# A change to a kernel

A Trainium2 kernel in raw Bass. Each change is traced through the code before it is run; then its result is given, and at the end why.

## The inputs

From the reference program:

~~~python
D_MODEL = 1024
BATCH = 1
SEQ = 512
DEPTH = 1
N_Q_HEADS = 16
N_KV_HEADS = 2
HEAD_DIM = 64
Q_GROUP = N_Q_HEADS // N_KV_HEADS
WINDOW = 128
BLOCK = 128
ATTN_W = N_Q_HEADS * HEAD_DIM
KV_W = N_KV_HEADS * HEAD_DIM
N_BUCKETS = 32
MAX_DISTANCE = 128
LRU_W = D_MODEL
LRU_BLOCKS = 8
LRU_BW = LRU_W // LRU_BLOCKS
CONV_W = 4
LRU_C = 8.0
N_EXPERTS = 16
N_GROUPS = 4
EXPERTS_PER_GROUP = N_EXPERTS // N_GROUPS
TOP_K = 2
EXPERT_FF = 512
ALPHA = (2 * DEPTH) ** 0.25
BETA = (8 * DEPTH) ** -0.25
LN_EPS = 1e-5
IN_SPLITS = (ATTN_W, KV_W, KV_W, LRU_W, LRU_W, D_MODEL, D_MODEL)
IN_W = sum(IN_SPLITS)
kernel_name = "hybrid_swa_rglru_grouped_moe_deepnorm_adaln"
~~~

The reference program's inputs, by name, type and shape:

~~~text
x: float32 [1, 512, 1024]
c: float32 [1, 1024]
ada_w: float32 [1, 1024, 6144]
ada_b: float32 [1, 6144]
w_in: float32 [1, 1024, 5376]
attn_sink: float32 [1, 16]
rel_bias: float32 [32, 16]
conv_w: float32 [1, 4, 1024]
conv_b: float32 [1, 1024]
lru_wa: float32 [1, 8, 128, 128]
lru_ba: float32 [1, 1024]
lru_wx: float32 [1, 8, 128, 128]
lru_bx: float32 [1, 1024]
lru_lambda: float32 [1, 1024]
w_out: float32 [1, 1024, 1024]
ln1_g: float32 [1, 1024]
ln1_b: float32 [1, 1024]
router_w: float32 [1024, 16]
router_b: float32 [16]
moe_w_gate: float32 [1, 16, 1024, 512]
moe_w_up: float32 [1, 16, 1024, 512]
moe_w_down: float32 [1, 16, 512, 1024]
ln2_g: float32 [1, 1024]
ln2_b: float32 [1, 1024]
~~~

## The kernel

This version passes the check below. Parts that the changes do not touch are left out, as marked.

~~~python
import math
from contextlib import ExitStack
import numpy as np
import concourse.bass as bass
from concourse import mybir
ALU = mybir.AluOpType
ACT = mybir.ActivationFunctionType
AX = mybir.AxisListType
F32 = mybir.dt.float32
F32R = mybir.dt.float32r
I32 = mybir.dt.int32
U32 = mybir.dt.uint32
P = 128
D = 1024
KT = D // P
T = 512
NT = T // P
NQ, HD = 16, 64
WIN = 128
NBUCKET, MAXDIST = 32, 128
NE, GRP, EPG = 16, 4, 4
FF = 512
FT = FF // P
ALPHA = 2 ** 0.25
EPS = 1e-5
LRU_C = 8.0
MASKED = -1e30
COL_Q, COL_K, COL_V, COL_LX = 0, 1024, 1152, 1280
COL_LG, COL_GA, COL_GB = 2304, 3328, 4352
TILES = ([("k", 0, COL_K), ("v", 0, COL_V)]
         + [("lx", i, COL_LX + P * i) for i in range(KT)]
         + [("q", i, COL_Q + P * i) for i in range(KT)]
         + [("lg", i, COL_LG + P * i) for i in range(KT)]
         + [("gb", i, COL_GB + P * i) for i in range(KT)]
         + [("ga", i, COL_GA + P * i) for i in range(KT)])
NPROJ = len(TILES)
AT = {(kind, i): s for s, (kind, i, _) in enumerate(TILES)}
NSLOT = NPROJ + 1
SPLITS = ([[s + 2] for s in range(39)] + [[41, 42], [43, 44], [45, 46], [47, 48], [49]])
NU = 16
START = [13 + (3 * n) // 2 for n in range(NU)]
UNIT_AT = {s: n for n, s in enumerate(START)}
NA2 = 16
A2_BUFS = 3
A2_AT = [2 + n // 2 for n in range(NA2 // 2)]
A2_BUF = [n % 3 for n in range(NA2 // 2)] + [2, 0, 1, 0, 1, 0, 2, 0]
A2_ROUND = [A2_BUF[:n].count(b) for n, b in enumerate(A2_BUF)]
A2_DVE = [4 + m for m in range(8)]
A2_SUM = [9, 12]
SUB = 32
NOVER = 31
NBLK = NE + NOVER
TCOL = NBLK + 5
NSLOTS = 3
C_ID, C_LOW, C_HOT, C_TOK, C_EXP, C_LT, C_GT, C_COLG, C_SEL, C_END = 0, 128, 256, 640, 644, 660, 676, 692, 693, 709
C_IOTA, C_ROW, C_FLIP = C_END, C_END + 64, C_END + 64 + P
FIRST, MORE, LAST, NUM = 0, NE, 2 * NE, 3 * NE
def constants():
    c = np.zeros((P, C_END + 64 + 2 * P), np.float32)
    c[:, C_ID:C_ID + P] = np.eye(P)
    c[:, C_LOW:C_LOW + P] = np.triu(np.ones((P, P)), 1)
    dist = np.arange(383) - 127
    exact = NBUCKET // 2
    d = np.maximum(dist, 0)
    df = np.maximum(d, 1).astype(np.float32)
    large = exact + (np.log(df / exact) / math.log(MAXDIST / exact) * (NBUCKET - exact)).astype(np.int32)
    bucket = np.where(d < exact, d, np.minimum(large, NBUCKET - 1))
    for j in range(383):
        if 0 <= dist[j] < WIN:
            c[bucket[j], C_HOT + j] = 1.0
        else:
            c[NBUCKET, C_HOT + j] = MASKED
    c[NBUCKET, C_HOT + 383] = MASKED
# ... lines 74 to 83 left out
def hybrid_layer(nc, x, c, ada_w, ada_b, w_in, attn_sink, rel_bias, conv_w, conv_b, lru_wa, lru_ba,
                 lru_wx, lru_bx, lru_lambda, w_out, ln1_g, ln1_b, router_w, router_b, moe_w_gate,
                 moe_w_up, moe_w_down, ln2_g, ln2_b, consts, out):
    def dram(name, shape, dt=F32):
        return nc.dram_tensor(name, shape, dt, kind="Internal").ap()
# ... lines 89 to 93 left out
    with ctx:
        base = 16512
        top = [base]
        def region(nbytes):
            at = top[0]
            top[0] += nbytes
            assert top[0] <= 229344, top[0]
            return at
        def at(offset, name, shape, dt=F32):
            size = 4 * int(np.prod(shape[1:]))
            assert offset + size <= 229344, name
            return nc.alloc_sbuf_tensor_at(name, shape, dt, offset=offset), offset + size
        KB = 1024
        R_S = region(5 * KB + 768)
        R_A = region(16 * KB)
        R_B = region(16 * KB)
        R_W = region(36 * KB)
        R_Q = region(16 * KB)
        R_U = region(32 * KB)
        R_Y = region(16 * KB)
        R_Z = region(32 * KB)
        R_T = region(38 * KB)
        def small(name, shape, dt=F32):
            t, end = at(small.at, name, shape, dt)
            small.at = (end + 31) // 32 * 32
            assert small.at <= R_A
            return t
        small.at = R_S
        cst = small("cst", [P, C_END])
        ident = cst[:, C_ID:C_ID + P]
        ones = small("ones", [P, P])
        pcol = small("pcol", [P, 64])
        k8 = small("k8", [P, KT])
# ... lines 127 to 199 left out
        assert o <= R_T + 8 * KB
        ada2 = [at(R_Z + 8 * KB * i, f"ada2_{i}", [P, 2 * D])[0] for i in range(A2_BUFS)]
        adab2, _ = at(R_Z + 24 * KB, "adab2", [P, 2, 512])
        mod2row, _ = at(R_Z + 28 * KB, "mod2row", [P, 2, 512])
        ln1row, _ = at(R_T + 12 * KB, "ln1row", [P, 2, 512])
        zrow, _ = at(R_Z, "zrow", [P, D])
# ... lines 206 to 217 left out
        def route(name, shape, dt=F32):
            t, route.at = at(route.at, name, shape, dt)
            route.at = (route.at + 31) // 32 * 32
            return t
# ... lines 222 to 284 left out
        psum = ctx.enter_context(nc.psum_tensor("psum", [P, 8, 512], F32))
        bank = [psum[:, i, :] for i in range(8)]
        scores = psum[:, 2:4, :].rearrange("p a (b s) -> p a b s", b=2)
        ptps = psum[:, 4:6, :].rearrange("p a (b h q) -> p a b h q", b=2, h=2)
        XB = (1, 2, 3, 5)
        def sem(name):
            return ctx.enter_context(nc.semaphore(name))
# ... lines 292 to 309 left out
        names = """setup_done pcol_ps bvec_ps xT_ps u_even u_odd mod1_ps mod1_sb u_hi u_lo split_hi split_lo proj_ps evac
            pcol_sb exp_small dve_order c_done bvec_sb conv_done lr_ps li_ps er_done ti_done
            ix_done ta_done m2_done sqrt_done h_done sc_ps mod1_row logit_done exp_done pt_ps pt_sb o_ps pn_done
            ya_done sq_done g_arg g_tanh gelu_done yb_done y_done y_hi y_lo ada2_used ada2_acc
            mod2_raw mod2_row wout_ps ln_sqrt_in ln_sqrt x1_done u2_done u2T_ps u2T_sb part_ps part_sb logits_ps
            rt_exp_in rt_exp m_done pos_ps ctrl_done pool_went pe_went y_zero z_done idx_ready onehots idx_ps slotw wcol_ps
            fin_z fin_s fin_sqrt xT_m_ps xgs_rdy xs_rdy gu_ps silu_done h_done_m
            hT_ps hT_sb d_ps y_ev fin_n fin_out v_ps v_sb idn_done pool_in t_done""".split()
        S = {n: sem(n) for n in names}
# ... lines 319 to 326 left out
        def load_gate_up(sp, e, slot, half):
            ks = slice(4 * half, 4 * half + 4)
            for m, v in enumerate((wg_v, wu_v)):
                sp.dma_start(wgu[slot][m][:, ks, :], v[e][:, ks, :]).then_inc(gu_in[slot][half], 16)
        def load_down(sp, e, slot):
            for half in range(2):
                sp.dma_start(wdn[slot][:, 2 * half:2 * half + 2, :], wd_v[e][:, half, :, :]).then_inc(dn_in[slot], 16)
        @block.sync
        def _(sp):
# ... lines 336 to 340 left out
            def load_tile(t):
                if t >= 3:
                    sp.wait_ge(S["split_lo"], t - 2)
                if t < NPROJ:
                    col = TILES[t][2]
                    sp.dma_start(raw[t % 3][:, :].rearrange("p (k n) -> p k n", k=KT),
                                 w_in_v[:, :, col:col + P]).then_inc(raw_in[t % 3], 16)
                else:
                    k = t - NPROJ
                    sp.dma_start(raw[t % 3][:, :], w_out[0, k * P:(k + 1) * P, :]).then_inc(raw_in[t % 3], 16)
            for t in range(3):
                load_tile(t)
            sp.wait_ge(S["bvec_sb"], 1)
            sp.dma_start(bias_vec_d, bvec[:, :]).then_inc(bias_dma, 16)
            sp.wait_ge(bias_dma, 16)
            def load_bias(hg):
                if hg >= 2:
                    sp.wait_ge(S["logit_done"], 4 * (hg - 1))
                for par in range(2):
                    src = bass.AP(bias_vec_d.tensor, (4 * hg + par) * 384, [[1, P], [2 * 384, 2], [1, 256]])
                    sp.dma_start(bias[hg % 2][:, par, :, :], src).then_inc(bias_in[hg % 2], 16)
            sp.wait_ge(S["mod1_ps"], 8)
            sp.dma_start(wax[:, 0, :, :], lru_wa[0].rearrange("h i j -> i h j")).then_inc(lruw_in, 16)
            sp.dma_start(wax[:, 1, :, :], lru_wx[0].rearrange("h i j -> i h j")).then_inc(lruw_in, 16)
            for t in range(3, NPROJ + KT):
                load_tile(t)
                if t == 10:
                    load_bias(0)
                if t == START[4] - 3:
                    sp.wait_ge(S["mod2_row"], 2)
                    load_bias(1)
                if t == START[8] - 1:
                    load_bias(2)
                if t == START[12] - 1:
                    load_bias(3)
                if t == 17:
                    for h in range(2):
                        sp.wait_ge(S["mod2_row"], h + 1)
                        for g in range(4):
                            sp.dma_start(mod_d[h, g:g + 1, :], mod2row[32 * g:32 * g + 1, h, :]).then_inc(mod2_out, 16)
            sp.wait_ge(mod2_out, 16 * 8)
            mod_flat = mod_d.rearrange("h g n -> (h g n)")
            def row_of(i):
                return mod_flat[i * D:(i + 1) * D].partition_broadcast(P)
            sp.wait_ge(S["proj_ps"], NPROJ - 2)
            sp.dma_start(gate1r[:, :], row_of(0)).then_inc(rows_in, 16)
            sp.dma_start(a2r[:, :], row_of(3)).then_inc(rows_in, 16)
            sp.wait_ge(S["proj_ps"], NPROJ - 1)
            sp.dma_start(b2r[:, :], row_of(1)).then_inc(rows_in, 16)
            sp.wait_ge(S["proj_ps"], NPROJ)
            for t in range(NT):
                sp.dma_start(x1[:, t, :], x[0, t * P:(t + 1) * P, :]).then_inc(x1_in, 16)
            sp.wait_ge(S["y_lo"], KT)
            load_gate_up(sp, 0, 0, 0)
            load_gate_up(sp, 0, 0, 1)
            load_down(sp, 0, 0)
            sp.wait_ge(S["wout_ps"], 2 * NT)
            sp.dma_start(iota[:, :], consts[:, C_IOTA:C_IOTA + 64 + P]).then_inc(iota_in, 16)
            for g in range(4):
                sp.dma_start(gate2c[32 * g:32 * g + 32, :],
# ... lines 401 to 416 left out
            sp.dma_start(be2r[:, :], ln2_b[0].partition_broadcast(P)).then_inc(rows_in, 16)
            def refill(e, slot, last):
                sp.wait_ge(S["gu_ps"], last + 1)
                load_gate_up(sp, e, slot, 0)
                load_gate_up(sp, e, slot, 1)
                sp.wait_ge(S["d_ps"], last + 1)
                load_down(sp, e, slot)
            with sp.Fori(1, 5) as trip:
                for slot in range(NSLOTS):
                    last = sp.value_load(ctrl[0:1, bass.ds(3 * trip + (LAST + slot - 3), 1)], min_val=0, max_val=NBLK - 1)
                    refill(3 * trip + slot, slot, last)
            last = sp.value_load(ctrl[0:1, LAST + 12:LAST + 13], min_val=0, max_val=NBLK - 1)
            refill(15, 0, last)
            for t in range(NT):
                sp.wait_ge(S["fin_out"], t + 1)
# ... lines 432 to 434 left out
        def _(pool):
# ... lines 436 to 438 left out
            pool.dma_start(flip[:, :], consts[:, C_FLIP:C_FLIP + P]).then_inc(flip_in, 16)
            for n in range(NA2):
                j, half = (n // 2, n % 2) if n < 8 else (4 + n % 4, (n - 8) // 4)
                if n == A2_BUFS:
                    for h in range(2):
# ... lines 444 to 454 left out
                if 3 <= n < 11:
                    pool.wait_ge(S["ada2_used"], n - 2)
                if n == 11:
                    pool.wait_ge(S["ada2_acc"], 2)
# ... lines 459 to 462 left out
                if n == 14:
                    pool.wait_ge(S["ada2_used"], 9)
                if n == 15:
                    pool.wait_ge(S["ada2_acc"], 6)
                pool.dma_start(ada2[A2_BUF[n]][:, :], ada_v[:, j, (2 + 2 * half) * D:(4 + 2 * half) * D])\
                    .then_inc(ada2_sem[A2_BUF[n]], 16)
            pool.wait_ge(S["ada2_used"], 10)
            pool.memset(zrow[:, :], 0.0).then_inc(S["z_done"], 1)
            pool.wait_ge(S["z_done"], 1)
# ... lines 472 to 479 left out
            def gather(par):
                pool.indirect_dma_start(xring[par][:, :], None, u2_g,
                                        bass.IndirectOffsetOnAxis(ap=idn[par][:, 0:1], axis=0)).then_inc(gath[par], 16)
# ... lines 483 to 503 left out
            for t in range(NT):
                at_row = [bass.IndirectOffsetOnAxis(ap=yrow[:, r, t:t + 1], axis=0) for r in range(2)]
                if t == 0:
                    pool.indirect_dma_start(fin[t][1][:, :], None, y_d, at_row[0]).then_inc(fgather[t], 16)
                else:
                    pool.indirect_dma_start(x1[:, t, :], None, y_d, at_row[0], compute_op=ALU.add).then_inc(fgather[t], 16)
                pool.indirect_dma_start(fin[t][2][:, :], None, y_d, at_row[1]).then_inc(fgather[t], 16)
        @block.scalar
        def _(act):
            A = act.activation
# ... lines 514 to 533 left out
            def split(t):
                act.wait_ge(raw_in[t % 3], 16 * (t // 3 + 1))
                if t < NPROJ:
# ... lines 537 to 539 left out
                    A(whi[t % 3][:, :, :], raw[t % 3][:, :].rearrange("p (k n) -> p k n", k=KT), ACT.Copy)\
                        .then_inc(S["split_hi"], 1)
                else:
                    k = t - NPROJ
                    act.wait_ge(mod2_out, 16 * 8)
# ... lines 545 to 550 left out
            for k in range(KT):
                bias_, scale_ = mod1[:, k:k + 1], mod1[:, 8 + k:9 + k]
                if k % 2 == 1:
                    act.wait_ge(S["u_odd"], k // 2 + 1)
                    A(uh[:, k, :], uT[:, k, :], ACT.Copy).then_inc(S["u_hi"], 1)
                else:
                    act.wait_ge(S["xT_ps"], k + 1)
                    A(uh[:, k, :], bank[XB[k % 4]], ACT.Identity, bias=bias_, scale=scale_).then_inc(S["u_hi"], 1)
# ... lines 559 to 562 left out
            def evacuate(s):
# ... lines 564 to 581 left out
                elif kind == "gb":
# ... lines 583 to 585 left out
                    A(gt[i % 2][:, :], b, ACT.Tanh, scale=0.5).then_inc(S["evac"], 1)
                else:
                    act.wait_ge(S["yb_done"], min(KT, KT - 1 + i))
                    if i >= 2:
                        act.wait_ge(S["y_done"], i - 1)
                    A(gt[i % 2][:, :], b, ACT.Tanh, scale=0.5).then_inc(S["evac"], 1)
            for s in range(NPROJ + 2):
# ... lines 593 to 595 left out
                if n is not None:
# ... lines 597 to 599 left out
                    if n % 4 == 0:
                        A(ptb[:, :, :, 0, :], ptps[:, :, :, 0, :], ACT.Copy).then_inc(S["pt_sb"], 1)
                    else:
                        A(ptb[:, :, :, :, :], ptps[:, :, :, :, :], ACT.Copy).then_inc(S["pt_sb"], 1)
                i = s - 5
# ... lines 605 to 610 left out
                if 0 <= i < KT:
                    act.wait_ge(S["li_ps"], i + 1)
                    A(ix[:, i, :], bank[7], ACT.Sigmoid, bias=pcol[:, 48 + i:49 + i]).then_inc(S["ti_done"], 1)
                    act.wait_ge(S["er_done"], i + 1)
                    A(yb[:, i, :], dec[:, i, :], ACT.Tanh, scale=k8[:, i:i + 1]).then_inc(S["t_done"], 1)
# ... lines 616 to 622 left out
                if s in (6, 8):
                    h = 1 if s == 6 else 0
                    act.wait_ge(S["v_ps"], 5 - h)
                    A(kk[h][:, :], bank[4 + h], ACT.Copy).then_inc(S["v_sb"], 1)
# ... lines 627 to 645 left out
                if n is not None:
                    act.wait_ge(S["logit_done"], n + 1)
                    hi = P if n % 4 == 0 else 256
                    for a in range(2):
                        for b in range(2):
# ... lines 651 to 658 left out
            def ln_sqrt(t):
                act.wait_ge(S["ln_sqrt_in"], t + 1)
                A(rstd[:, t:t + 1], aggr[:, t, 1:2], ACT.Sqrt, bias=epst[:, 0:1]).then_inc(S["ln_sqrt"], 1)
            def store_u2(t):
                act.wait_ge(S["u2_done"], t + 1)
                act.dma_start(u2_d[t * P:(t + 1) * P, :], u2[t][:, :]).then_inc(u2_st[t % 2], 16)
            def u2_columns(t):
                if t >= 2:
                    act.wait_ge(S["part_ps"], t - 1)
                for half in range(2):
                    act.wait_ge(S["u2T_ps"], 2 * t + half + 1)
                    A(u2T[t % 2][:, 4 * half:4 * half + 4, :], bank[4 + half].rearrange("p (k n) -> p k n", k=4), ACT.Copy)\
                        .then_inc(S["u2T_sb"], 1)
            def logit_parts(t):
                act.wait_ge(S["part_ps"], t + 1)
                if t >= 1:
                    act.wait_ge(S["logits_ps"], t)
                A(lgT[:, :], bank[6][:, 128:256], ACT.Copy).then_inc(S["part_sb"], 1)
# ... lines 677 to 696 left out
            def gated(b):
                act.wait_ge(S["gu_ps"], b + 1)
                A(hsil[64:128, :], psum[0:64, 0, 0:256], ACT.Silu).then_inc(S["silu_done"], 1)
            def x_columns(b, again=True):
                act.wait_ge(S["xT_m_ps"], b + 2)
                if again:
                    act.wait_ge(S["xs_rdy"], b)
                A(xs[:, :, :, :], bank[1][:, 0:256].rearrange("p (c j i) -> p c j i", c=2, j=4), ACT.Copy)\
                    .then_inc(S["xs_rdy"], 1)
            def y_store(b, q):
                act.wait_ge(S["y_ev"], b + 2)
                for g in range(4):
                    act.dma_start(y_v[g, bass.ds(b * SUB, SUB), :], ysb[q][32 * g:32 * g + 32, :]).then_inc(y_st[q], 16)
            x_columns(0, again=False)
            for b in range(4):
                gated(b)
# ... lines 713 to 724 left out
            def moments(t):
                z, spare = fin[t][0][:, :], fin[t][1][:, :]
                act.wait_ge(S["fin_z"], t + 1)
                A(fsum[:, t, 1:2], fsum[:, t, 0:1], ACT.Copy, scale=-1.0 / D).then_inc(S["fin_s"], 1)
                act.wait_ge(S["fin_s"], 2 * t + 1)
                A(spare, z, ACT.Square, bias=fsum[:, t, 1:2], accum_out=fsum[:, t, 2:3]).then_inc(S["fin_s"], 1)
                act.wait_ge(S["fin_s"], 2 * t + 2)
                A(rstd[:, t:t + 1], fsum[:, t, 2:3], ACT.Sqrt, bias=epst[:, 0:1], scale=1.0 / D).then_inc(S["fin_sqrt"], 1)
# ... lines 733 to 736 left out
        def _(dve):
            V = nc.vector
            n_order = [0]
            def mark(ins):
                n_order[0] += 1
                ins.then_inc(S["dve_order"], 1)
                return n_order[0]
            def chain(ins):
                dve.wait_ge(S["dve_order"], mark(ins))
            V.memset(ones[:, :], 1.0).then_inc(S["setup_done"], 1)
            V.memset(rbs[NBUCKET:NBUCKET + 1, :], 1.0).then_inc(S["setup_done"], 1)
            V.memset(xpad[:, 0:3], 0.0).then_inc(S["setup_done"], 1)
# ... lines 749 to 759 left out
            def split(t):
                dve.wait_ge(S["split_hi"], t + 1)
                if t < NPROJ:
                    r3 = raw[t % 3][:, :].rearrange("p (k n) -> p k n", k=KT)
                    V.tensor_tensor(wlo[t % 3][:, :, :], r3, whi[t % 3][:, :, :].bitcast(F32), ALU.subtract)\
                        .then_inc(S["split_lo"], 1)
                else:
                    k = t - NPROJ
                    V.tensor_tensor(wol[k][:, :], raw[t % 3][:, :], woh[k][:, :].bitcast(F32), ALU.subtract)\
                        .then_inc(S["split_lo"], 1)
# ... lines 770 to 778 left out
            def u_low(k):
                dve.wait_ge(S["u_hi"], k + 1)
                if k % 2 == 0:
                    dve.wait_ge(S["u_even"], k // 2 + 1)
                else:
                    dve.wait_ge(S["u_odd"], k // 2 + 1)
                V.tensor_tensor(ul[:, k, :], uT[:, k, :], uh[:, k, :].bitcast(F32), ALU.subtract).then_inc(S["u_lo"], 1)
# ... lines 786 to 789 left out
                u_low(k)
                u_low(k + 1)
                if k == 0:
                    split(0)
            split(1)
            dve.wait_ge(S["u_lo"], KT)
            dve.wait_ge(S["exp_small"], 2)
            chain(V.tensor_scalar(tiny[:, 3, :], tiny[:, 1, :], 2.0, None, ALU.add))
            chain(V.reciprocal(tiny[:, 3, :], tiny[:, 3, :]))
            chain(V.tensor_tensor(tiny[:, 3, :], tiny[:, 3, :], tiny[:, 1, :], ALU.mult))
            chain(V.tensor_tensor(tiny[:, 4, :], tiny[:, 3, :], tiny[:, 3, :], ALU.mult))
            chain(V.tensor_scalar(tiny[:, 5, :], tiny[:, 4, :], 1.0 / 19, 1.0 / 17, ALU.mult, ALU.add))
            for m in (15, 13, 11, 9, 7, 5, 3, 1):
                chain(V.tensor_tensor(tiny[:, 5, :], tiny[:, 5, :], tiny[:, 4, :], ALU.mult))
                chain(V.tensor_scalar(tiny[:, 5, :], tiny[:, 5, :], 1.0 / m, None, ALU.add))
            chain(V.scalar_tensor_tensor(tiny[:, 5, :], tiny[:, 5, :], 2.0, tiny[:, 3, :], ALU.mult, ALU.mult))
            chain(V.scalar_tensor_tensor(tiny[:, 5, :], tiny[:, 2, :], 0.0, tiny[:, 5, :], ALU.max, ALU.add))
            mark(V.tensor_scalar(k8[:, :], tiny[:, 5, :], LRU_C, None, ALU.mult))
            mark(V.tensor_scalar(nk8[:, :], tiny[:, 5, :], -LRU_C, None, ALU.mult))
            dve.wait_ge(S["setup_done"], 5)
            dve.wait_ge(S["pool_in"], 16 * 2)
            chain(V.tensor_copy(sinkp[:, :].rearrange("p (g a b) -> p g a b", g=4, a=2),
                                sinkt[:, :].rearrange("p (g b a) -> p g a b", g=4, a=2)))
            for s in range(NPROJ + 2):
                if s == A2_SUM[-1] + 1:
                    dve.wait_ge(S["ada2_used"], 10)
                    dve.wait_ge(late_in, 16 * 14)
                    for h in range(2):
                        V.tensor_tensor(mod2row[:, h, :], bank[2 + h], adab2[:, h, :], ALU.add).then_inc(S["mod2_raw"], 1)
                    dve.wait_ge(S["mod2_raw"], 2)
                    gate1_, shift2, scale2 = mod2row[0:64, 0, :], mod2row[64:P, 0, :], mod2row[64:P, 1, :]
                    g1_, b1_ = ln1row[64:P, 0, :], ln1row[64:P, 1, :]
                    chain(V.tensor_scalar(scale2, scale2, 1.0, None, ALU.add))
                    mark(V.tensor_scalar(gate1_, gate1_, 0.5, None, ALU.mult))
                    chain(V.tensor_tensor(b1_, b1_, scale2, ALU.mult))
                    V.tensor_tensor(scale2, scale2, g1_, ALU.mult).then_inc(S["mod2_row"], 1)
                    V.tensor_tensor(shift2, shift2, b1_, ALU.add).then_inc(S["mod2_row"], 1)
                n = UNIT_AT.get(s - 2)
                if n is not None:
                    r = n % 4
                    dve.wait_ge(S["exp_done"], 5 * (n + 1))
                    chain(V.tensor_tensor(rden[:, r, :], rsum[:, r, :], sm[:, r, :], ALU.add))
                    chain(V.reciprocal(rden[:, r, :], rden[:, r, :]))
                    for a in range(2):
                        for b in range(2):
                            v = ssb[n % 2][:, a, b, 0:P if r == 0 else 256]
                            V.tensor_scalar(v, v, rden[:, r, 2 * a + b:2 * a + b + 1], None, ALU.mult)\
                                .then_inc(S["pn_done"], 1)
                n = UNIT_AT.get(s - 1)
                if n is not None:
                    hg, first = n // 4, n % 4 == 0
                    hi = P if first else 256
                    r, sl = n % 4, ssb[n % 2][:, :, :, 0:hi]
                    dve.wait_ge(S["sc_ps"], n + 1)
                    dve.wait_ge(bias_in[hg % 2], 32 * (hg // 2 + 1))
# ... lines 845 to 854 left out
                    V.tensor_tensor(sm[:, r, :], sinkp[:, 4 * hg:4 * hg + 4], mx[:, r, :], ALU.subtract)\
                        .then_inc(S["logit_done"], 1)
                for t in SPLITS[s]:
                    split(t)
                i = s - 5
                if 0 <= i < KT:
                    dve.wait_ge(S["ti_done"], i + 1)
                    V.tensor_tensor(ix[:, i, :], ix[:, i, :], xc[i % 2][:, :], ALU.mult).then_inc(S["ix_done"], 1)
                i = s - 3
                if 0 <= i < KT:
                    dve.wait_ge(S["evac"], AT["lx", i] + 1)
                    v = xc[i % 2]
                    if i >= 2:
                        dve.wait_ge(S["li_ps"], i - 1)
                        dve.wait_ge(S["ix_done"], i - 1)
                    chain(V.tensor_scalar(v[:, :], xpad[:, 0:T], pcol[:, i:i + 1], pcol[:, 32 + i:33 + i],
                                          ALU.mult, ALU.add))
                    for j in range(1, 4):
                        ins = V.scalar_tensor_tensor(v[:, :], xpad[:, j:j + T], pcol[:, 8 * j + i:8 * j + i + 1],
                                                     v[:, :], ALU.mult, ALU.add)
                        if j < 3:
                            chain(ins)
                        else:
                            ins.then_inc(S["conv_done"], 1)
                if s in A2_DVE:
                    m = A2_DVE.index(s)
                    b, a, j = A2_BUF[8 + m], 2 - m // 4, 4 + m % 4
                    dve.wait_ge(ada2_sem[b], 16 * (A2_ROUND[8 + m] + 1))
                    if m % 4 == 0:
                        V.tensor_scalar(ada2[a][:, :], ada2[a][:, :], cact[:, j:j + 1], None, ALU.mult).then_inc(S["ada2_acc"], 1)
                    else:
                        dve.wait_ge(S["ada2_acc"], m)
                        V.scalar_tensor_tensor(ada2[a][:, :], ada2[b][:, :], cact[:, j:j + 1], ada2[a][:, :],
                                               ALU.mult, ALU.add).then_inc(S["ada2_acc"], 1)
                if 14 <= s <= 16:
                    for i in ((0, 1), (2, 3, 4), (5, 6, 7))[s - 14]:
                        dve.wait_ge(S["ta_done"], i + 1)
                        k_ = mark(V.tensor_tensor(tt[i % 2][:, :], dec[:, i, :], dec[:, i, :], ALU.mult))
                        dve.wait_ge(S["dve_order"], k_)
                        V.scalar_tensor_tensor(yb[:, i, :], tt[i % 2][:, :], 1.0, yb[:, i, :], ALU.add, ALU.mult)\
                            .then_inc(S["m2_done"], 1)
                i = s - 18
                if 0 <= i < KT:
                    dve.wait_ge(S["sqrt_done"], 1)
                    dve.wait_ge(S["ix_done"], i + 1)
                    chain(V.scalar_tensor_tensor(ix[:, i, :], ix[:, i, :], 1.0, yb[:, i, :], ALU.mult, ALU.mult))
                    V.tensor_tensor_scan(yb[:, i, :], dec[:, i, :], ix[:, i, :], 0.0, ALU.mult, ALU.add)\
                        .then_inc(S["h_done"], 1)
                i = s - (AT["lg", 0] + 1)
                if 0 <= i < KT:
# ... lines 905 to 934 left out
            def by_k(row):
                return row[:, :].rearrange("t (p k) -> t p k", k=KT)
# ... lines 937 to 968 left out
            def ranks(out3, in3, n):
                i_of = in3.unsqueeze(3).to_broadcast([P, n, 4, 4])
                j_of = in3.unsqueeze(2).to_broadcast([P, n, 4, 4])
                ge = cge[:, 0:16 * n].rearrange("p (g i j) -> p g i j", i=4, j=4)
                flat = cge[:, 0:16 * n].rearrange("p (g m) -> p g m", m=16)
                chain(V.tensor_tensor(ge, i_of, j_of, ALU.subtract))
                chain(V.tensor_tensor(flat, flat, cst[:, C_LT:C_LT + 16].unsqueeze(1).to_broadcast([P, n, 16]), ALU.is_ge))
                chain(V.tensor_reduce(out3, cge[:, 0:16 * n].rearrange("p (g i j) -> p g j i", i=4, j=4), AX.X, ALU.add))
# ... lines 977 to 988 left out
            two = [P, 2, NT, NE]
            def of_choice(out_, v4):
                chain(V.tensor_tensor(t128[:, :, :, :], r2[:, :, :, :], v4, ALU.mult))
                return mark(V.tensor_reduce(out_, t128[:, :, :, :], AX.X, ALU.add))
            k_ = of_choice(wr[:, :, :], sc[:, :, :].unsqueeze(1).to_broadcast(two))
            dve.wait_ge(S["dve_order"], k_)
# ... lines 995 to 1012 left out
            dve.wait_ge(S["dve_order"], k_ovc)
            k_ovi = mark(V.tensor_tensor_scan(ovi[:, :], ones[:, 0:NE], ovc[:, :], 0.0, ALU.mult, ALU.add))
            dve.wait_ge(S["dve_order"], k_wb)
            within = cgt[:, 0:15 * 2 * NT].rearrange("p (m j) -> p m j", j=15)
# ... lines 1017 to 1054 left out
            def gate_times_up(b):
                dve.wait_ge(S["silu_done"], b + 1)
                V.tensor_tensor(h_sb[64:128, :], psum[64:128, 0, 0:256], hsil[64:128, :], ALU.mult).then_inc(S["h_done_m"], 1)
            def h_columns(b, again=True):
                dve.wait_ge(S["hT_ps"], b + 1)
                if again:
                    dve.wait_ge(S["hT_sb"], b)
                V.tensor_copy(hT[:, :, :, :], bank[2][:, 0:128].rearrange("p (c a i) -> p c a i", c=2, a=2))\
                    .then_inc(S["hT_sb"], 1)
            def settle(t):
                z = x1[:, t, :]
                chain(V.scalar_tensor_tensor(z, z, aggr[:, t, 0:1], g1r[:, :], ALU.subtract, ALU.mult))
                V.scalar_tensor_tensor(z, z, rstd[:, t:t + 1], b1r[:, :], ALU.mult, ALU.add).then_inc(S["x1_done"], 1)
# ... lines 1068 to 1070 left out
            def y_weighted(b, q, stored):
                dve.wait_ge(S["d_ps"], b + 1)
                dve.wait_ge(y_st[q], stored)
                V.scalar_tensor_tensor(ysb[q][:, :], bank[3][:, 0:256], wcol[:, bass.ds(b, 1)], gate2c[:, :],
                                       ALU.mult, ALU.mult).then_inc(S["y_ev"], 1)
# ... lines 1076 to 1082 left out
            nblk = dve.value_load(ctrl[0:1, NUM:NUM + 1], min_val=NE, max_val=NBLK)
            last = dve.value_load(ctrl[0:1, LAST + NE - 1:LAST + NE], min_val=NE - 1, max_val=NBLK - 1)
            with dve.Fori(NT, nblk, 4) as b:
                for j in range(4):
                    h_columns(b + (j - 1))
                    gate_times_up(b + j)
                    if j == 0:
                        y_weighted(b - 1, 3, b * 16)
                    else:
                        y_weighted(b + (j - 1), j - 1, b * 16 + 64)
            more_quads = last // 4
            h_columns(more_quads * 4 + 3)
            y_weighted(more_quads * 4 + 3, 3, more_quads * 64 + 64)
            dve.wait_ge(rows_in, 16 * 5)
            dve.wait_ge(S["x1_done"], NT)
            def residual(t):
                z, ya_, yb_ = fin[t]
                dve.wait_ge(fgather[t], 32)
                if t == 0:
                    chain(V.tensor_tensor(x1[:, t, :], x1[:, t, :], ya_[:, :], ALU.add))
                V.tensor_tensor_reduce(z[:, :], x1[:, t, :], yb_[:, :], 1.0, 0.0, ALU.add, ALU.add, fsum[:, t, 0:1])\
                    .then_inc(S["fin_z"], 1)
            def normalise(t):
                z, ya_, yb_ = fin[t]
                dve.wait_ge(S["fin_sqrt"], t + 1)
                chain(V.reciprocal(rstd[:, t:t + 1], rstd[:, t:t + 1]))
                chain(V.scalar_tensor_tensor(z[:, :], z[:, :], fsum[:, t, 1:2], g2r[:, :], ALU.add, ALU.mult))
                V.scalar_tensor_tensor(z[:, :], z[:, :], rstd[:, t:t + 1], be2r[:, :], ALU.mult, ALU.add)\
                    .then_inc(S["fin_out"], 1)
            residual(0)
            for t in range(NT):
                if t + 1 < NT:
                    residual(t + 1)
                normalise(t)
        @block.tensor
        def _(pe):
            mmul = nc.tensor.matmul
            pe.sem_inc(S["xT_m_ps"], 1)
            pe.wait_ge(const_in, 16)
            pe.wait_ge(param_in, 16 * 9)
            nc.tensor.transpose(bank[7][:, 0:64], prm[:, :], ident[0:64, 0:64]).then_inc(S["pcol_ps"], 1)
            pe.wait_ge(S["setup_done"], 5)
            pe.wait_ge(S["pool_in"], 16 * 2)
            mmul(psum[0:NQ, 6, 0:384], rbs[:, :], cst[0:NBUCKET + 1, C_HOT:C_HOT + 384], start=True, stop=True)\
                .then_inc(S["bvec_ps"], 1)
            def modulate(j, weights, out_, done, turn=0):
                for g in range(4):
                    r = 32 * ((g + turn) % 4)
                    ins = mmul(out_[r:r + 32, :], cact[:, j:j + 1].to_broadcast([P, 32]),
                               weights[:, g * 512:(g + 1) * 512], start=(j == 0), stop=(j == 7))
                ins.then_inc(done, 1)
            pe.wait_ge(S["c_done"], 1)
            for j in range(8):
                pe.wait_ge(ada1_sem[j], 16)
                modulate(j, ada1[:, j, :], bank[4], S["mod1_ps"])
            pe.wait_ge(S["mod1_row"], 1)
            for c in range(4):
                ins = nc.tensor.transpose(bank[0][:, c * P:(c + 1) * P], mod1row[:, c * P:(c + 1) * P], ident)
            ins.then_inc(S["mod1_ps"], 1)
            for k in range(KT):
                pe.wait_ge(x_in[k // 4], 16)
                if k >= 4:
                    pe.wait_ge(S["u_hi"], k - 3)
                    pe.wait_ge(S["u_even"], (k - 4) // 2 + 1)
                    if k % 2 == 1:
                        pe.wait_ge(S["u_odd"], (k - 4) // 2 + 1)
                for t in range(NT):
                    ins = nc.tensor.transpose(bank[XB[k % 4]][:, t * P:(t + 1) * P], x_sb[:, t, k * P:(k + 1) * P], ident)
                ins.then_inc(S["xT_ps"], 1)
            def project(s):
                h, l = whi[s % 3], wlo[s % 3]
                pe.wait_ge(S["split_lo"], s + 1)
                if s >= 2:
                    pe.wait_ge(S["evac"], s - 1)
                elif s == 1:
                    pe.wait_ge(S["u_lo"], KT)
                for k in range(KT):
                    if s == 0:
                        pe.wait_ge(S["u_lo"], k + 1)
                    mmul(bank[s % 2], h[:, k, :], uh[:, k, :], start=(k == 0), stop=False)
                    mmul(bank[s % 2], h[:, k, :], ul[:, k, :], start=False, stop=False)
                    ins = mmul(bank[s % 2], l[:, k, :], uh[:, k, :], start=False, stop=(k == KT - 1))
                ins.then_inc(S["proj_ps"], 1)
            for s in range(NPROJ):
                project(s)
                for n in range(NA2 // 2):
                    if A2_AT[n] == s:
                        pe.wait_ge(ada2_sem[A2_BUF[n]], 16 * (A2_ROUND[n] + 1))
                        modulate(n // 2, ada2[A2_BUF[n]], bank[2 + n % 2], S["ada2_used"], 2 * (n % 2))
                if s in A2_SUM:
                    h = A2_SUM.index(s)
                    pe.wait_ge(S["ada2_acc"], 4 * h + 4)
                    for g in range(4):
                        r = 32 * ((g + 2 * h) % 4)
                        ins = mmul(bank[2 + h][r:r + 32, :], ones[:, 0:32], ada2[2 - h][:, g * 512:(g + 1) * 512],
                                   start=False, stop=True)
                    ins.then_inc(S["ada2_used"], 1)
                if s == 3:
                    pe.wait_ge(S["evac"], 2)
                    pe.wait_ge(flip_in, 16)
                    for t in range(NT):
                        ins = nc.tensor.transpose(bank[4][:, t * P:(t + 1) * P], kk[1][:, t * P:(t + 1) * P], ident)
                    ins.then_inc(S["v_ps"], 1)
                    for t in range(NT):
                        ins = nc.tensor.transpose(bank[5][:, t * P:(t + 1) * P], tt[0][:, t * P:(t + 1) * P], ident)
                    ins.then_inc(S["v_ps"], 1)
                if s == 5:
                    pe.wait_ge(S["v_sb"], 2)
                    mmul(bank[4], flip[:, :], tt[0][:, :], start=True, stop=True).then_inc(S["v_ps"], 1)
                if s in (5, 7):
                    h = 1 if s == 5 else 0
                    if h == 0:
                        pe.wait_ge(S["v_sb"], 4)
                    for t in range(NT):
                        cols_ = kk[0][:, t * P + 64 * h:t * P + 64 * h + 64]
                        for g in range(2):
                            ins = mmul(psum[64 * g:64 * g + 64, 4 + h, (NT - 1 - t) * P:(NT - t) * P], cols_, flip[:, :],
                                       start=True, stop=True)
                    ins.then_inc(S["v_ps"], 1)
                n = UNIT_AT.get(s - 3)
                if n is not None:
# ... lines 1204 to 1206 left out
                    if n >= 1:
                        pe.wait_ge(S["ya_done"], n)
                    halves = [0] if blk_ == 0 else [0, 1]
                    for half in halves:
                        for a in range(2):
                            ins = mmul(psum[64 * a:64 * a + 64, 6, 0:256].rearrange("p (b q) -> p b q", b=2),
                                       vv[:, blk_ - half, kv * HD:(kv + 1) * HD], ptb[:, a, :, half, :],
                                       start=(half == 0), stop=(half == halves[-1]))
                    ins.then_inc(S["o_ps"], 1)
                n = UNIT_AT.get(s - 2)
                if n is not None:
# ... lines 1218 to 1220 left out
                    for a in range(2):
                        for b in range(2):
                            for half in ([0] if n % 4 == 0 else [0, 1]):
                                ins = nc.tensor.transpose(ptps[:, a, b, half, :],
                                                          ssb[n % 2][:, a, b, half * P:(half + 1) * P], ident)
                    ins.then_inc(S["pt_ps"], 1)
                n = UNIT_AT.get(s)
                if n is not None:
                    hg, blk_ = n // 4, n % 4
                    j0, hi = (3 - blk_) * P, P if blk_ == 0 else 256
                    pe.wait_ge(S["evac"], AT["q", 2 * hg + 1] + 1)
                    pe.wait_ge(S["v_sb"], 5)
                    if n == 0:
                        pe.wait_ge(S["mod2_raw"], 2)
                    if n >= 1:
                        pe.wait_ge(S["logit_done"], n)
                    for b in range(2):
                        for a in range(2):
                            rows_ = slice(64 * a, 64 * a + 64)
                            ins = mmul(scores[:, a, b, 0:hi], q_sb[rows_, 2 * hg + b, blk_ * P:(blk_ + 1) * P],
                                       kk[hg // 2][rows_, j0:j0 + hi], start=True, stop=True)
                    ins.then_inc(S["sc_ps"], 1)
                i = s - 4
                if 0 <= i < KT:
                    pe.wait_ge(S["conv_done"], i + 1)
                    pe.wait_ge(lruw_in, 32)
                    if i >= 1:
                        pe.wait_ge(S["er_done"], i)
                        pe.wait_ge(S["ti_done"], i)
                    mmul(bank[6], wax[:, 0, i, :], xc[i % 2][:, :], start=True, stop=True).then_inc(S["lr_ps"], 1)
                    mmul(bank[7], wax[:, 1, i, :], xc[i % 2][:, :], start=True, stop=True).then_inc(S["li_ps"], 1)
            def to_router(t):
                pe.wait_ge(S["u2_done"], t + 1)
                for half in range(2):
                    if t >= 1:
                        pe.wait_ge(S["u2T_sb"], 2 * t - 1 + half)
                    for k in range(4 * half, 4 * half + 4):
                        ins = nc.tensor.transpose(psum[:, 4 + half, (k % 4) * P:(k % 4 + 1) * P],
                                                  u2[t][:, k * P:(k + 1) * P], ident)
                    ins.then_inc(S["u2T_ps"], 1)
            def logit_parts(t):
                if t == 0:
                    pe.wait_ge(late_in, 16 * 14)
                if t >= 1:
                    pe.wait_ge(S["part_sb"], t)
                for half in range(2):
                    pe.wait_ge(S["u2T_sb"], 2 * t + half + 1)
                    for g in range(4):
                        ins = mmul(psum[32 * g:32 * g + 32, 6, 128:256], rw[:, 4 * half + g, :], u2T[t % 2][:, 4 * half + g, :],
                                   start=(half == 0), stop=(half == 1), skip_group_check=True)
                ins.then_inc(S["part_ps"], 1)
            def logits(t):
                pe.wait_ge(S["part_sb"], t + 1)
                o_ = bank[6][:, t * NE:(t + 1) * NE]
                mmul(o_, ones[0:1, :], rbr[:, :], start=True, stop=False, skip_group_check=True)
                mmul(o_, lgT[:, :], cst[:, C_SEL:C_SEL + NE], start=False, stop=True, skip_group_check=True)\
                    .then_inc(S["logits_ps"], 1)
            def out_product(t, n, k):
                o_ = bank[2 * (t % 2) + n]
                a, b = yh[:, k, t * P:(t + 1) * P], yl[:, k, t * P:(t + 1) * P]
                cols = slice(n * 512, (n + 1) * 512)
                mmul(o_, a, woh[k][:, cols], start=(k == 0), stop=False)
                mmul(o_, a, wol[k][:, cols], start=False, stop=False)
                return mmul(o_, b, woh[k][:, cols], start=False, stop=(k == KT - 1))
            def out_tile(t):
                if t == 1:
# ... lines 1287 to 1307 left out
            taken = mm[:, :, :].rearrange("p t e -> p (t e)")
            mmul(bank[7][:, 0:64], cst[:, C_LOW:C_LOW + P], taken, start=True, stop=False, skip_group_check=True)
            for t in range(1, NT):
                mmul(bank[7][:, NE * t:64], ones[:, :], taken[:, 0:64 - NE * t], start=False, stop=(t == NT - 1),
                     skip_group_check=True)
            for t in range(NT):
                ins = mmul(bank[7][:, 64:80], ones[:, :], mm[:, t, :], start=(t == 0), stop=(t == NT - 1), skip_group_check=True)
            ins.then_inc(S["pos_ps"], 1)
            for t in range(NT):
                for r in range(2):
                    pe.wait_ge(S["onehots"], 2 * t + r + 1)
                    ins = mmul(bank[7][:, 128:128 + TCOL], at_pos[:, r, t, :], at_blk[:, r, t, :],
                               start=(t == 0 and r == 0), stop=(t == NT - 1 and r == 1), skip_group_check=True)
            ins.then_inc(S["idx_ps"], 1)
            def slot_weights():
                for t in range(NT):
                    for r in range(2):
                        pe.wait_ge(S["slotw"], 2 * t + r + 1)
                        ins = mmul(bank[7][:, 256:256 + TCOL], at_pos[:, r, t, :].bitcast(F32), at_w[:, r, t, :],
                                   start=(t == 0 and r == 0), stop=(t == NT - 1 and r == 1), skip_group_check=True)
                ins.then_inc(S["wcol_ps"], 1)
            slot_weights()
            def x_transpose(b):
                pe.wait_ge(S["xgs_rdy"], b + 1)
                for c in range(2):
                    ins = nc.tensor.transpose(bank[1][:, c * P:(c + 1) * P], xgs[:, c * P:(c + 1) * P], ident)
                ins.then_inc(S["xT_m_ps"], 1)
            def h_transpose(b):
                pe.wait_ge(S["h_done_m"], b + 1)
                pe.sem_inc(S["pe_went"], 1)
                for c in range(2):
                    ins = nc.tensor.transpose(bank[2][:, c * 64:(c + 1) * 64], h_sb[64:128, bass.ds(c, P, 2)],
                                              ident[64:128, 64:128])
                ins.then_inc(S["hT_ps"], 1)
            def gate_up(b, slot, landed=None):
                pe.wait_ge(S["xs_rdy"], b + 1)
                for k in range(KT):
                    if landed is not None and k % 4 == 0:
                        pe.wait_ge(gu_in[slot][k // 4], landed)
                    for g in range(4):
                        ins = mmul(psum[32 * g:32 * g + 32, 0, 0:256], xs[:, k % 2, k // 2, :],
                                   wgu[slot][g // 2][:, k, (g % 2) * 256:(g % 2) * 256 + 256],
                                   start=(k == 0), stop=(k == KT - 1))
                ins.then_inc(S["gu_ps"], 1)
            def down(b, slot, landed):
                pe.wait_ge(S["hT_sb"], b + 1)
                pe.wait_ge(S["y_ev"], b + 1)
                pe.wait_ge(dn_in[slot], landed)
                for k in range(FT):
                    for g in range(4):
                        ins = mmul(psum[32 * g:32 * g + 32, 3, 0:256], hT[:, k % 2, k // 2, :],
                                   wdn[slot][:, k, g * 256:(g + 1) * 256], start=(k == 0), stop=(k == FT - 1))
                ins.then_inc(S["d_ps"], 1)
            def more_blocks(first, more, slot, landed):
                with pe.If(more > 0):
                    with pe.Fori(0, more) as j:
                        b = first + 1 + j
                        h_transpose(b - 1)
                        gate_up(b, slot)
                        x_transpose(b + 1)
                        down(b - 1, slot, landed)
# ... lines 1369 to 1374 left out
            with pe.Fori(0, 5) as trip:
                for n, (slot, prev) in enumerate(((1, 0), (2, 1), (0, 2))):
                    first = pe.value_load(ctrl[0:1, bass.ds(3 * trip + (FIRST + n + 1), 1)], min_val=1, max_val=NBLK - 1)
                    more = pe.value_load(ctrl[0:1, bass.ds(3 * trip + (MORE + n + 1), 1)], min_val=0, max_val=NOVER)
                    landed = trip * 32 + (64 if slot == 0 else 32)
                    h_transpose(first - 1)
                    gate_up(first, slot, landed)
# ... lines 1382 to 1387 left out
            pe.wait_ge(S["d_ps"], nblk)
            for done in ("gu_ps", "xT_m_ps", "hT_ps", "d_ps"):
                pe.sem_inc(S[done], 3)
_INS = ["x", "c", "ada_w", "ada_b", "w_in", "attn_sink", "rel_bias", "conv_w", "conv_b", "lru_wa", "lru_ba",
        "lru_wx", "lru_bx", "lru_lambda", "w_out", "ln1_g", "ln1_b", "router_w", "router_b", "moe_w_gate",
        "moe_w_up", "moe_w_down", "ln2_g", "ln2_b"]
def kernel(**inputs):
    import concourse.bacc as _bacc
    from concourse.bass_utils import run_bass_kernel_spmd as _run
    nc = _bacc.Bacc("TRN2", target_bir_lowering=False, num_devices=1)
    arrays, args = {}, []
    for name in _INS + ["consts"]:
        a = constants() if name == "consts" else np.ascontiguousarray(inputs[name])
        arrays[f"in_{name}_dram"] = a
        args.append(nc.dram_tensor(f"in_{name}_dram", a.shape, mybir.dt.from_np(a.dtype), kind="ExternalInput").ap())
    out = nc.dram_tensor("out_0_dram", (1, T, D), F32, kind="ExternalOutput").ap()
# ... lines 1404 to 1407 left out
~~~

## The check

Each version is built for the chip and then run in the instruction-level simulator with its race detector on. The run must end, and the outputs must be finite and agree with the reference within bounds. A version can fail by a data race, a semaphore race, a deadlock, NaN or inf, wrong values, a read of memory that it has not written, or a refusal by the build. The simulator fills memory that was never written with NaN and refuses most reads of bytes that still belong to an earlier tile.

## Change 1, to the kernel above

~~~diff
--- before.py
+++ after.py
@@ -42,11 +42,11 @@
 UNIT_AT = {s: n for n, s in enumerate(START)}
 NA2 = 16
 A2_BUFS = 3
-A2_AT = [2 + n // 2 for n in range(NA2 // 2)]
+A2_AT = [2 + (11 * n) // NA2 for n in range(NA2 // 2)]
 A2_BUF = [n % 3 for n in range(NA2 // 2)] + [2, 0, 1, 0, 1, 0, 2, 0]
 A2_ROUND = [A2_BUF[:n].count(b) for n, b in enumerate(A2_BUF)]
-A2_DVE = [4 + m for m in range(8)]
-A2_SUM = [9, 12]
+A2_DVE = [7, 8, 8, 9, 10, 11, 12, 13]
+A2_SUM = [10, 14]
 SUB = 32
 NOVER = 31
 NBLK = NE + NOVER
@@ -366,14 +366,14 @@
                 load_tile(t)
                 if t == 10:
                     load_bias(0)
-                if t == START[4] - 3:
+                if t == START[4] - 2:
                     sp.wait_ge(S["mod2_row"], 2)
                     load_bias(1)
                 if t == START[8] - 1:
                     load_bias(2)
                 if t == START[12] - 1:
                     load_bias(3)
-                if t == 17:
+                if t == 19:
                     for h in range(2):
                         sp.wait_ge(S["mod2_row"], h + 1)
                         for g in range(4):
@@ -811,12 +811,16 @@
             chain(V.tensor_copy(sinkp[:, :].rearrange("p (g a b) -> p g a b", g=4, a=2),
                                 sinkt[:, :].rearrange("p (g b a) -> p g a b", g=4, a=2)))
             for s in range(NPROJ + 2):
-                if s == A2_SUM[-1] + 1:
-                    dve.wait_ge(S["ada2_used"], 10)
+                if s == 13:
+                    dve.wait_ge(S["ada2_used"], 9)
                     dve.wait_ge(late_in, 16 * 14)
                     for h in range(2):
                         V.tensor_tensor(mod2row[:, h, :], bank[2 + h], adab2[:, h, :], ALU.add).then_inc(S["mod2_raw"], 1)
+                if s == A2_SUM[-1] + 1:
+                    dve.wait_ge(S["ada2_used"], 10)
                     dve.wait_ge(S["mod2_raw"], 2)
+                    V.tensor_tensor(mod2row[:, 1, :], bank[7], mod2row[:, 1, :], ALU.add).then_inc(S["mod2_raw"], 1)
+                    dve.wait_ge(S["mod2_raw"], 3)
                     gate1_, shift2, scale2 = mod2row[0:64, 0, :], mod2row[64:P, 0, :], mod2row[64:P, 1, :]
                     g1_, b1_ = ln1row[64:P, 0, :], ln1row[64:P, 1, :]
                     chain(V.tensor_scalar(scale2, scale2, 1.0, None, ALU.add))
@@ -1125,11 +1129,11 @@
             pe.wait_ge(S["pool_in"], 16 * 2)
             mmul(psum[0:NQ, 6, 0:384], rbs[:, :], cst[0:NBUCKET + 1, C_HOT:C_HOT + 384], start=True, stop=True)\
                 .then_inc(S["bvec_ps"], 1)
-            def modulate(j, weights, out_, done, turn=0):
+            def modulate(j, weights, out_, done, turn=0, last=7):
                 for g in range(4):
                     r = 32 * ((g + turn) % 4)
                     ins = mmul(out_[r:r + 32, :], cact[:, j:j + 1].to_broadcast([P, 32]),
-                               weights[:, g * 512:(g + 1) * 512], start=(j == 0), stop=(j == 7))
+                               weights[:, g * 512:(g + 1) * 512], start=(j == 0), stop=(j == last))
                 ins.then_inc(done, 1)
             pe.wait_ge(S["c_done"], 1)
             for j in range(8):
@@ -1168,14 +1172,16 @@
                 for n in range(NA2 // 2):
                     if A2_AT[n] == s:
                         pe.wait_ge(ada2_sem[A2_BUF[n]], 16 * (A2_ROUND[n] + 1))
-                        modulate(n // 2, ada2[A2_BUF[n]], bank[2 + n % 2], S["ada2_used"], 2 * (n % 2))
+                        modulate(n // 2, ada2[A2_BUF[n]], bank[2 + n % 2], S["ada2_used"], 2 * (n % 2), 7 if n % 2 == 0 else 3)
                 if s in A2_SUM:
                     h = A2_SUM.index(s)
                     pe.wait_ge(S["ada2_acc"], 4 * h + 4)
+                    if h == 1:
+                        pe.wait_ge(S["ti_done"], KT)
                     for g in range(4):
                         r = 32 * ((g + 2 * h) % 4)
-                        ins = mmul(bank[2 + h][r:r + 32, :], ones[:, 0:32], ada2[2 - h][:, g * 512:(g + 1) * 512],
-                                   start=False, stop=True)
+                        ins = mmul(bank[7 if h else 2][r:r + 32, :], ones[:, 0:32], ada2[2 - h][:, g * 512:(g + 1) * 512],
+                                   start=(h == 1), stop=True)
                     ins.then_inc(S["ada2_used"], 1)
                 if s == 3:
                     pe.wait_ge(S["evac"], 2)
~~~

### Trace

**Step 1. The diff by hunk.**
- Constants: `A2_AT` (PE slots of the eight modulations), `A2_DVE` (Vector slots of eight accumulation steps, now a list written by hand), `A2_SUM` (9, 12 become 10, 14).
- Sync queue: `load_bias(1)` moves from t == 16 to t == 17, since START[4] = 13 + 6 = 19. The `mod_d` stores move from t == 17 to t == 19.
- Vector: the two `mod2row` adds now run at s == 13 behind `ada2_used` 9. At s == 15 a third add takes bank 7 into `mod2row[:, 1, :]`, and `mod2_raw` reaches 3.
- PE `modulate`: new argument `last`, which is 3 for odd n.
- PE sums: h == 1 writes bank 7 with `start=True`, behind `ti_done` 8.

**Step 2. `A2_AT`.** (11 * n) // 16 for n = 0..7 gives 0, 0, 1, 2, 2, 3, 4, 4, so the slots are 2, 2, 3, 4, 4, 5, 6, 6. `A2_BUF` is 0, 1, 2, 0, 1, 2, 0, 1 and then 2, 0, 1, 0, 1, 0, 2, 0. Is any n skipped or out of order? The consumer is `for n in range(NA2 // 2): if A2_AT[n] == s`, which visits every n with that slot, so the repeated slots 2, 4 and 6 each run both modulations. `ada2_used` reaches 8 at PE s = 6. The Pool refills n = 3..10 wait for `ada2_used` n - 2, that is 1 to 8, so all of those counts are supplied.

**Step 3. `A2_DVE` = [7, 8, 8, 9, 10, 11, 12, 13].** The consumer has a different form:
`if s in A2_DVE:` and `m = A2_DVE.index(s)`.
This sits directly in `for s in range(NPROJ + 2)`, with no inner loop over m. By hand:
- s = 7: index 0, so m = 0.
- s = 8: `index` returns the first match, so m = 1. The body runs once.
- s = 9: index 3, so m = 3.
- s = 10, 11, 12, 13: m = 4, 5, 6, 7.

Is m = 2 traced anywhere? The value 8 at position 2 can never be returned by `index`, so no instruction exists for m = 2. Eight steps were listed and seven are emitted.

**Step 4. What m = 2 would have incremented.**
- m = 0 waits `ada2_sem[2]` for 16 * 3 (`A2_ROUND[8]` = 2, from n = 2 and 5), multiplies `ada2[2]` in place, and increments `ada2_acc` to 1.
- m = 1 has b = `A2_BUF[9]` = 0 and round 3, so it waits `ada2_sem[0]` for 64. It then waits `ada2_acc` 1, and increments to 2.
- m = 3 has b = `A2_BUF[11]` = 0 and round 4, so it waits `ada2_sem[0]` for 80. The DMA n = 11 behind that count waits `pool.wait_ge(S["ada2_acc"], 2)`, which holds after m = 1.
- Then `dve.wait_ge(S["ada2_acc"], m)` with m = 3 needs 3, and the count is 2.

Could another instruction supply the third increment? The printed code increments `ada2_acc` only in the two branches of this block on the Vector engine. The Pool lines 444 to 454 and 459 to 462 are left out. Their printed neighbours on Pool only wait on the semaphore. All increments after m = 1 come from m = 3 and later, which stand behind this wait in the same instruction stream.

**Step 5. Following the stop.** The Vector engine's own instruction stream stands at s = 9 with a wait that nothing can meet. Its later splits are not issued: SPLITS[9] = [11] and onward come after the block at s = 2..8 but not past this point within s = 9. The order inside the loop body is splits, then `ix`, then the convolution, then the A2 block. So at s = 9 split(11) and convolution i = 6 have already been issued, and `split_lo` ends at 12.

PE can project tiles up to s = 11 by `pe.wait_ge(S["split_lo"], s + 1)`. However, at s = 10 the block `if s in A2_SUM` with h = 0 waits for `ada2_acc` 4, which never comes. PE stops there. Sync stops in `load_tile` for want of `split_lo`, and Activation stops behind `proj_ps` or `split_hi` inputs. No engine holds an increment that frees the Vector engine.

**Step 6. Does a fault come earlier, before s = 9?** The buffers used by m = 0 and m = 1 are `ada2[2]` and `ada2[0]`. DMA n = 8 into buffer 2 waits `ada2_used` 6, and the modulation n = 5 that last read buffer 2 is the sixth increment. DMA n = 9 into buffer 0 waits 7, and n = 6 is the seventh. The Trainium skill's DMA page states that a full increment of 16 means all the data has landed, so the Vector reads at 48 and 64 follow the data. No race shows here.

**Step 7. Bank 7 and the new matmul, briefly.** Bank 7 is last written by PE in the LRU block at i = s - 4 = 7, that is s = 11, and read by Activation for `ti_done`. The sum at s = 14 waits `ti_done` 8, which closes that reuse. With `start=True` on four row ranges of 32, each lies in its own quadrant, and the Trainium skill's PSUM page has the clear act per bank and quadrant, so the four do not clear one another. The Vector add with bank 7 has one PSUM input and one SBUF input, which is legal.

**Step 8. Bank 2 and 3 groups.** Even n ends with h = 0's `start=False, stop=True`. Odd n stops at j = n // 2 = 3, which is n = 7. The Vector reads both at s = 13 behind `ada2_used` 9, after both groups. The scores of unit 0 wait `mod2_raw` 2 before overwriting banks 2 and 3. That order closes.

**Step 9. Sync moves.** The wait for `mod2_row` 2 at t = 17 is met at Vector s = 15, which needs tiles only up to split(16). Tile 17 has been loaded already, so no cycle comes from this move itself. The stores at t = 19 repeat waits that are met by then.

**Step 10. Weighing.** The moved sums and bank 7 trace as ordered. The list `A2_DVE` with two 8s, read through `index`, drops step m = 2, and step m = 3 waits for a count of 3 where 2 is the most that can arrive. This holds on every schedule, and it is met before the missing term could show in the values. The forecast is a hang.

Verdict before the run: it deadlocks (chance of passing: 2 in 100).

### Result

The version deadlocked.

~~~text
DeadlockException: Deadlock detected!
simulate(): machine quiescent with 25 timeline(s) still parked — deadlock:
  Core 0: DVE waits for an instruction of its own.
  The program has branches, so an instruction said to be still to come may never run.
  Core 0: DVE is stuck at I-1898 (TensorScalarPtr, kernel.py:891): ada2_acc (Sem199) is 2 and must be >= 3. DVE I-1898 (TensorScalarPtr, kernel.py:891) would add 1, but DVE is stuck at it; 4 more instructions would add to it.
  Core 0: ACT is stuck at I-898 (Activation, kernel.py:607): lr_ps (Sem172) is 6 and must be >= 7. PE I-3495 (Matm
~~~

## Trying a fix

Steps 3 and 4 found it: A2_DVE.index(s) drops m = 2 at the second 8. The stuck TensorScalarPtr is m = 3, at ada2_acc 2 against 3, and m = 4 to 7 are the four more increments. The repair must emit every listed step; ACT's line is cut.

~~~diff
--- before.py
+++ after.py
@@ -881,6 +881,5 @@
                         else:
                             ins.then_inc(S["conv_done"], 1)
-                if s in A2_DVE:
-                    m = A2_DVE.index(s)
+                for m in [m_ for m_, slot_ in enumerate(A2_DVE) if slot_ == s]:
                     b, a, j = A2_BUF[8 + m], 2 - m // 4, 4 + m % 4
                     dve.wait_ge(ada2_sem[b], 16 * (A2_ROUND[8 + m] + 1))
~~~

Slot 8 now emits m = 1 and m = 2, so ada2_acc reaches 8 and all waits of m hold. Step m = 2 needs ada2_sem[1] at 64; its DMA n = 10 waits for ada2_used 8, supplied at PE s = 6. The new risk was hidden: the sum at s = 14 reads ada2[1] after unit 0 has started behind mod2_raw 2, and left-out allocations might overlap that buffer. Otherwise the counts close. Chance of passing: 83 in 100.

The patched version passed the check.

The pass confirms that the eight accumulation steps now run and that the hidden overlap feared in the forecast, a guess about left-out allocations, does not show in the simulator; the patched version was not run on a chip. The patch cures the fault and gives up no part of the change: slot 8 holds both steps. The bank 7 sum and the Sync moves passed with it, but no run tested either alone.

## Why change 1 failed

The deciding rule comes from the code: a wait whose count no remaining instruction can supply never ends. A chip would hang too; the Trainium skill's page on debugging hangs lists unsatisfiable semaphore waits as a cause. Before the change, `[4 + m for m in range(8)]` had distinct values, which made the lookup by `index` safe.

The trace in hindsight. Steps 3 and 4 decided it, and their counts recompute.

Step 5 is false on "Activation stops behind `proj_ps` or `split_hi` inputs": the message has it waiting for `lr_ps`, 6 against 7. PE likely stops at s = 10 on `ada2_acc` 4, before it issues the LRU matmuls for i = 6, which would supply that seventh count. The words "Its later splits are not issued: SPLITS[9] = [11] and onward" are wrong for split(11), which precedes the stuck block; the step itself then counts `split_lo` 12 correctly.

Step 4 left Pool lines unseen; the message's count of 2, with four increments to come, settles that doubt. Steps 6 to 9 found no second fault. The patched version keeps the code that they trace, so its pass supports them in the simulator; it was not run on a chip.

To carry over. When a schedule list that is looked up with `in` and `index` is retimed, check that its values stay distinct; a repeated value silently drops a step, so count the emitted increments against every wait on that semaphore.
